# A change to a kernel

A Trainium2 kernel in Tile. Each change is traced through the code before it is run; then its result is given, and at the end why.

## The inputs

From the reference program:

~~~python
D_MODEL = 1024
BATCH = 1
SEQ = 512
DEPTH = 1
CHUNK = 64
N_MEM = 256
EPS = 1e-6
NEG_INF = -1e30
N_NORMS = 6
BRANCH_DIM = D_MODEL // 2
N_BRANCH = 3
HEAD_DIM = 64
A_Q_HEADS = BRANCH_DIM // HEAD_DIM
A_KV_HEADS = 2
A_GROUP = A_Q_HEADS // A_KV_HEADS
A_Q_DIM = A_Q_HEADS * HEAD_DIM
A_KV_DIM = A_KV_HEADS * HEAD_DIM
WINDOW = 128
WINDOW_CHUNKS = WINDOW // CHUNK
ATT_BLOCK = 128
SGU_CHUNK = 128
SGU_GROUPS = 4
SGU_DIM = BRANCH_DIM
SGU_GROUP_DIM = SGU_DIM // SGU_GROUPS
POOL_WINDOWS = (2, 4, 8, 16)
POOL_GROUPS = 4
POOL_DIM = BRANCH_DIM
POOL_GROUP_DIM = POOL_DIM // POOL_GROUPS
IN_SIZES = (A_Q_DIM, A_KV_DIM, A_KV_DIM, SGU_DIM, SGU_DIM, POOL_DIM, N_BRANCH * D_MODEL)
IN_DIM = A_Q_DIM + 2 * A_KV_DIM + 2 * SGU_DIM + POOL_DIM + N_BRANCH * D_MODEL
MEM_HEADS = 4
MEM_HEAD_DIM = 128
MEM_DIM = MEM_HEADS * MEM_HEAD_DIM
D_FF = 4 * D_MODEL
kernel_name = "hybrid_gated_parallel_streaming_trunk"
_drawn_inputs = setup_inputs
def setup_inputs(seed: int = 0) -> dict:
    key = jax.random.key(seed)
    ks = jax.random.split(key, 20)
    f32 = jnp.float32
    def dense(k, shape, fan_in):
        return jax.random.normal(k, shape, f32) * (fan_in ** -0.5)
    return {
        "x": jax.random.normal(ks[0], (BATCH, SEQ, D_MODEL), f32),
        "mem": jax.random.normal(ks[1], (BATCH, N_MEM, D_MODEL), f32),
        "g_norm": 1.0 + 0.1 * jax.random.normal(ks[2], (DEPTH, N_NORMS, D_MODEL), f32),
        "g_mem": 1.0 + 0.1 * jax.random.normal(ks[3], (DEPTH, D_MODEL), f32),
        "w_in": dense(ks[4], (DEPTH, D_MODEL, IN_DIM), D_MODEL),
        "attn_sinks": 0.5 * jax.random.normal(ks[5], (DEPTH, A_Q_HEADS), f32),
        "w_spatial": dense(ks[6], (DEPTH, SGU_GROUPS, SGU_CHUNK, SGU_CHUNK), SGU_CHUNK),
        "b_spatial": 1.0 + 0.1 * jax.random.normal(ks[7], (DEPTH, SGU_GROUPS, SGU_CHUNK), f32),
        "g_sgu": 1.0 + 0.1 * jax.random.normal(ks[8], (DEPTH, SGU_DIM), f32),
        "w_pool": dense(ks[9], (DEPTH, POOL_GROUPS, POOL_GROUP_DIM, POOL_GROUP_DIM), POOL_GROUP_DIM),
        "pool_scale": 1.0 + 0.1 * jax.random.normal(ks[10], (DEPTH, POOL_DIM), f32),
        "w_branch": dense(ks[11], (DEPTH, N_BRANCH, BRANCH_DIM, D_MODEL), BRANCH_DIM),
        "w_out": dense(ks[12], (DEPTH, D_MODEL, D_MODEL), D_MODEL),
        "w_q_mem": dense(ks[13], (DEPTH, D_MODEL, MEM_DIM), D_MODEL),
        "w_kv_mem": dense(ks[14], (DEPTH, D_MODEL, 2 * MEM_DIM), D_MODEL),
        "w_o_mem": dense(ks[15], (DEPTH, MEM_DIM, D_MODEL), MEM_DIM),
        "w_up": dense(ks[16], (DEPTH, D_MODEL, D_FF), D_MODEL),
        "w_down": dense(ks[17], (DEPTH, D_FF, D_MODEL), D_FF),
    }
def setup_inputs(seed=0):
    import zlib
    import numpy as np
    out = dict(_drawn_inputs(seed))
    spreads = {}
    factors = {'attn_sinks': 23.983}
    for name, (base, spread) in spreads.items():
        noise = np.random.default_rng([zlib.crc32(name.encode()), seed]).standard_normal(out[name].shape)
        drawn = base * np.exp(spread * noise) if base else spread * noise
        out[name] = __import__('jax').numpy.asarray(drawn.astype(out[name].dtype))
    for name, factor in factors.items():
        out[name] = (out[name] * factor).astype(out[name].dtype)
    return out
~~~

## The kernel

This version passes the check below.

~~~python
import math
from contextlib import ExitStack
import numpy as np
import concourse.bass as bass
import concourse.tile as tile
from concourse import mybir
from concourse._compat import with_exitstack
F32 = mybir.dt.float32
F32R = mybir.dt.float32r
AF = mybir.ActivationFunctionType
ALU = mybir.AluOpType
AX = mybir.AxisListType
P = 128
D = 1024
S = 512
NT = S // P
KD = D // P
HALF = 256
M = 256
EPS = 1e-6
NEG = -8e30
NSLOT, NHALF, NBIG = 45, 9, 8
WARM = 8
LAG = 2
FILL0 = 2
AHEAD = 4
NU0 = 2
UPK, UP0 = 4, 6
T_Q = 0
T_K = T_Q + 4
T_V = T_K + 1
T_SV = T_V + 1
T_SU = T_SV + 4
T_PC = T_SU + 4
T_GATE = T_PC + 4
T_BR = T_GATE + 24
T_OUT = T_BR + 12
T_QM = T_OUT + 8
T_KM = T_QM + 4
T_VM = T_KM + 4
T_OM = T_VM + 4
T_UP = T_OM + 4
T_DN = T_UP + 32
START = (T_K, T_V, T_Q)
N_W = T_DN + 32
C_ID, C_MA, C_M0, C_RC = 0, 128, 384, 640
C_N = 656
V_G, V_GM, V_PS = 0, 48, 56
V_N = 60
@with_exitstack
def trunk(ctx: ExitStack, tc: tile.TileContext, xT, memT, wst, cst, vec, rows, wsp, wpl, out):
    nc = tc.nc
    per = ctx.enter_context(tc.tile_pool(name="per", bufs=1))
    wp = ctx.enter_context(tc.tile_pool(name="wp", bufs=1))
    sl = ctx.enter_context(tc.tile_pool(name="sl", bufs=1))
    pp = ctx.enter_context(tc.tile_pool(name="pp", bufs=8, space=bass.MemoryType.PSUM))
    cs = per.tile([P, C_N], F32, name="cs")
    vc = per.tile([P, V_N], F32, name="vc")
    ident = cs[:, C_ID:C_ID + P]
    ones = per.tile([P, 1], F32, name="ones")
    mhalf = per.tile([P, 4], F32, name="mhalf")
    nc.vector.memset(ones, 1.0)
    nc.vector.memset(mhalf, -0.5)
    def slot(name, dt=F32, shape=None):
        return sl.tile(shape or [P, S], dt, name=name, tag="slot", bufs=NSLOT)
    def half(name):
        return sl.tile([P, HALF], F32, name=name, tag="half", bufs=NHALF)
    def tiny(name):
        return sl.tile([P, 4], F32, name=name, tag=name, bufs=3)
    def pair(name, shape=None):
        return slot(name + "h", F32R, shape), slot(name + "l", F32R, shape)
    def bank(name="ps"):
        return pp.tile([P, 512], F32, name=name, tag="ps")
    keep = tc.keep_in_program_order
    def mm(*args, **kw):
        keep(nc.tensor.matmul(*args, **kw))
    def turn(o, i):
        keep(nc.tensor.transpose(o, i, ident))
    wdma = {}
    def wtiles(i):
        return [wp.tile([P, 1024], dt, name=f"w{c}{i}", tag=f"w{c}", bufs=n)
                for c, dt, n in (("raw", F32, 2), ("hi", F32R, 8), ("lo", F32R, 8))]
    def wtile(i, fence=()):
        raw, hi, lo = wtiles(i)
        wdma[i] = nc.sync.dma_start(raw, wst[i]).ins
        with ExitStack() as c:
            for ins in fence:
                c.enter_context(tc.issue_after(ins))
            split(hi, lo, raw)
        return hi, lo
    def after(i, dst, src):
        with tc.issue_after(wdma[i]):
            nc.sync.dma_start(dst, src)
    def free(ins):
        return ins
    def split(hi, lo, src, order=free):
        return (order(nc.scalar.copy(hi, src)).ins,
                order(nc.vector.tensor_tensor(lo, src, hi.bitcast(F32), op=ALU.subtract)).ins)
    def split_scaled(hi, lo, src, g, order=free):
        order(nc.scalar.activation(hi, src, AF.Identity, scale=g))
        order(nc.vector.scalar_tensor_tensor(lo, src, g, hi.bitcast(F32), op0=ALU.mult, op1=ALU.subtract))
    def mm3(o, a, b, first, last):
        mm(o, lhsT=a[0], rhs=b[0], start=first, stop=False)
        mm(o, lhsT=a[0], rhs=b[1], start=False, stop=False)
        mm(o, lhsT=a[1], rhs=b[0], start=False, stop=last)
    def blk(w, j, n=P):
        return tuple(z[:, j * n:(j + 1) * n] for z in w)
    def cut(act, lo, hi):
        return tuple(z[:, lo:hi] for z in act)
    def halfcut(hf):
        return hf * HALF, (hf + 1) * HALF
    def gemm(w, act, j0, nk, ps, lo=0, hi=S):
        for k in range(nk):
            mm3(ps, blk(w, j0 + k), cut(act[k], lo, hi), k == 0, k == nk - 1)
    def sqacc(sacc, src, first, n, eng=None, order=free):
        if first:
            order(nc.scalar.activation(sacc, src, AF.Square))
        else:
            sq = half("sq") if n == HALF else slot("sq")
            order(nc.scalar.activation(sq, src, AF.Square))
            order((eng or nc.vector).tensor_tensor(sacc, sacc, sq, op=ALU.add))
    class Rstd:
        def __init__(self, sacc, n, dim=D):
            self.t = n // P
            ps = bank()
            for i in range(self.t):
                mm(ps[:, i:i + 1], lhsT=sacc[:, i * P:(i + 1) * P], rhs=ones, start=True, stop=True)
            ms, self.rs = tiny("ms"), sl.tile([P, 4], F32, name="rs", tag="rs", bufs=4)
            nc.vector.tensor_scalar(ms[:, :self.t], ps[:, :self.t], 1.0 / dim, EPS, op0=ALU.mult, op1=ALU.add)
            nc.gpsimd.tensor_tensor(self.rs[:, :self.t], ms[:, :self.t], mhalf[:, :self.t], op=ALU.pow)
        def spread(self):
            ps = bank()
            for i in range(self.t):
                mm(ps[:, i * P:(i + 1) * P], lhsT=self.rs[:, i:i + 1].broadcast_to([P, P]), rhs=ident,
                   start=True, stop=True)
            return ps[:, :self.t * P]
        def copied(self):
            n = self.t * P
            t = half("rb") if n == HALF else slot("rb")
            self.end = nc.vector.tensor_copy(t, self.spread()).ins
            return t
    mg = []
    with ExitStack() as c1:
        a = c1.enter_context(tc.tile_pool(name="a", bufs=1))
        warm, ps = slot("warm"), bank()
        nc.vector.memset(warm, 0.0)
        nc.scalar.activation(warm[:, P:2 * P], warm[:, :P], AF.Identity)
        for _ in range(WARM):
            mm(ps[:, :P], lhsT=warm[:, :P], rhs=warm[:, :P], start=True, stop=True)
        x0 = [slot(f"x0_{k}") for k in range(KD)]
        xg = [pair(f"xg{k}") for k in range(KD)]
        sink = a.tile([P, 8], F32, name="sink", tag="sink")
        nc.sync.dma_start(vc, vec)
        raw = {i: wtiles(START[i]) for i in range(3)}
        order = [("x", 0), ("w", 0, 0), ("w", 1, 0), ("x", 1), ("x", 2), ("x", 3), ("w", 0, 1), ("w", 1, 1), ("x", 4),
                 ("x", 5), ("x", 6), ("x", 7)]
        for o in order:
            if o[0] == "x":
                nc.sync.dma_start(x0[o[1]], xT[o[1] * P:(o[1] + 1) * P, :])
            else:
                c = slice(o[2] * 512, (o[2] + 1) * 512)
                nc.sync.dma_start(raw[o[1]][0][:, c], wst[START[o[1]], :, c])
        nc.sync.dma_start(raw[2][0], wst[START[2]])
        nc.sync.dma_start(cs, cst)
        nc.sync.dma_start(sink, rows[0:1, 0:8].broadcast_to([P, 8]))
        for o in order:
            if o[0] == "x":
                split_scaled(*xg[o[1]], x0[o[1]], vc[:, V_G + o[1]:V_G + o[1] + 1], keep)
            else:
                c = slice(o[2] * 512, (o[2] + 1) * 512)
                r, h, l = raw[o[1]]
                split(h[:, c], l[:, c], r[:, c], keep)
        sacc = slot("sacc")
        for k in range(KD):
            if k == 3:
                split(*raw[2][1:], raw[2][0], keep)
            sqacc(sacc, x0[k], k == 0, S, order=keep)
        def block(i, w=None, fence=()):
            ps = bank()
            gemm(w or wtile(i, fence), xg, 0, KD, ps)
            return ps
        def scaled(ps, name):
            t = slot(name)
            nc.vector.tensor_tensor(t, ps, rb0, op=ALU.mult)
            return t
        pk, pv = bank(), bank()
        for k in range(KD):
            for ps, w in ((pk, raw[0][1:]), (pv, raw[1][1:])):
                mm3(ps, blk(w, k), xg[k], k == 0, k == KD - 1)
        pq = [block(T_Q, raw[2][1:])]
        r0 = Rstd(sacc, S)
        pq.append(block(T_Q + 1))
        rb0 = r0.copied()
        vs = scaled(pv, "vs")
        kk = pair("k")
        split(*kk, scaled(pk, "ks"))
        vh, vl = pair("v", [P, NT, P])
        q = []
        for b in range(4):
            if b > 1:
                pq.append(block(T_Q + b))
            q.append(pair(f"q{b}"))
            qend = split(*q[b], scaled(pq[b], f"qs{b}"))
        def quad(name, dt=F32R):
            return a.tile([P, 4, S], dt, name=name, tag="y", bufs=4)
        yah, yal = quad("yah"), quad("yal")
        nsink = a.tile([P, 8], F32, name="nsink", tag="nsink")
        with tc.issue_after(r0.end):
            nc.vector.tensor_scalar_mul(nsink, sink, -1.0)
        units = [(n, h) for n in range(NT) for h in range(2)]
        prob, ptr, exps, ends, stats, maxed = {}, {}, [], {}, {}, {}
        def scores(i):
            n, h = units[i]
            r = slice(h * 64, (h + 1) * 64)
            ks = max(n - 1, 0) * P
            mo = C_MA if n else C_M0
            mask = cs[:, mo:mo + 256].unsqueeze(1).broadcast_to([P, 2, 256])
            prob[i] = [slot(f"s{i}{bp}", F32, [P, 2, 256]) for bp in range(2)]
            mx, ng, es, den, rd = (tiny(z) for z in ("mx", "ng", "es", "den", "rd"))
            for bp in range(2):
                ps = bank()
                for j in range(2):
                    b = 2 * bp + j
                    mm3(ps[:, j * 256:(j + 1) * 256], tuple(z[r, n * P:(n + 1) * P] for z in q[b]),
                        tuple(z[r, ks:ks + 256] for z in kk), True, True)
                nc.vector.tensor_tensor(prob[i][bp], ps.rearrange("p (j k) -> p j k", j=2), mask, op=ALU.add)
                nc.vector.tensor_reduce(mx[:, 2 * bp:2 * bp + 2], prob[i][bp], op=ALU.max, axis=AX.X)
            sk = sink[:, 4 * h:4 * h + 4]
            nc.vector.scalar_tensor_tensor(ng, mx, -0.125, nsink[:, 4 * h:4 * h + 4], op0=ALU.mult, op1=ALU.min)
            maxed[i] = nc.vector.tensor_tensor(es, sk, ng, op=ALU.add).ins
            for b in range(4):
                s = prob[i][b // 2][:, b % 2, :]
                nc.scalar.activation(s, s, AF.Exp, bias=ng[:, b:b + 1], scale=0.125, accum_out=den[:, b:b + 1])
            exps.append(nc.scalar.activation(es, es, AF.Exp).ins)
            stats[i] = es, den, rd
        def normalised(i):
            es, den, rd = stats[i]
            with tc.issue_after(maxed[min(i + 1, len(units) - 1)]):
                nc.vector.tensor_tensor(den, den, es, op=ALU.add)
                nc.vector.reciprocal(rd, den)
                for bp in range(2):
                    s = prob[i][bp]
                    nc.vector.tensor_tensor(s, s, rd[:, 2 * bp:2 * bp + 2].unsqueeze(2).broadcast_to([P, 2, 256]),
                                            op=ALU.mult)
        def turned(i):
            n, h = units[i]
            ptr[i] = []
            for kb in range(2 if n else 1):
                pt = bank()
                for b in range(4):
                    turn(pt[:, b * P:(b + 1) * P], prob[i][b // 2][:, b % 2, kb * P:(kb + 1) * P])
                ptr[i].append(pair(f"t{i}{kb}"))
                ends[i] = split(*ptr[i][kb], pt)
        def mixed(i):
            n, h = units[i]
            r = slice(h * 64, (h + 1) * 64)
            ks = max(n - 1, 0)
            po = bank()
            nb = len(ptr[i])
            for kb in range(nb):
                mm3(po, (vh[:, ks + kb, :], vl[:, ks + kb, :]), ptr[i][kb], kb == 0, kb == nb - 1)
            po4 = po[r].rearrange("p (b i) -> p b i", b=4)
            split(yah[r, :, n * P:(n + 1) * P], yal[r, :, n * P:(n + 1) * P], po4)
        def fence(j):
            i = j - FILL0 - AHEAD
            if i >= 0:
                return exps[min(i, len(exps) - 1)], maxed[min(i, len(exps) - 1)]
            return qend if j > 1 else (r0.end,)
        ssv = a.tile([P, NT], F32, name="ssv", tag="ssv")
        vn, wsv = [], []
        def vgate(t):
            if not wsv:
                wsv.extend(wtile(T_SV + i, fence(8 + NU0 + i)) for i in range(4))
            ps = bank()
            for k in range(KD):
                mm3(ps, cut(xg[k], t * P, (t + 1) * P), blk(wsv[k // 2], k % 2, 512), k == 0, k == KD - 1)
            vn.append(ps)
        def vgelu(t):
            gv = slot(f"gv{t}")
            nc.scalar.activation(gv, vn[t], AF.Gelu_apprx_tanh, scale=r0.rs[:, t:t + 1])
            nc.scalar.activation(slot("sq"), gv, AF.Square, accum_out=ssv[:, t:t + 1])
            vn[t] = gv
        u = {}
        def ugate(g):
            u[g] = scaled(block(T_SU + g, None, fence(8 + g)), f"u{g}")
        def ugelu(g):
            nc.scalar.activation(u[g], u[g], AF.Gelu_apprx_tanh)
        sg0 = [quad("sg0a", F32), quad("sg0b", F32)]
        def gate0(d):
            nc.vector.tensor_tensor(sg0[d // 4][:, d % 4, :], block(T_GATE + d, None, fence(d)), rb0, op=ALU.mult)
        fill = [lambda d=d: gate0(d) for d in range(KD)] + [lambda g=g: ugate(g) for g in range(NU0)] + [
            lambda t=t: vgate(t) for t in range(NT)]
        for i in range(len(units) + LAG):
            if i == 0:
                for _ in range(FILL0):
                    fill.pop(0)()
            if i < len(units):
                scores(i)
            if 1 <= i <= len(units):
                normalised(i - 1)
            if i >= LAG:
                turned(i - LAG)
            fill.pop(0)()
            if i == 0:
                pt = bank()
                for n in range(NT):
                    turn(pt[:, n * P:(n + 1) * P], vs[:, n * P:(n + 1) * P])
                split(vh, vl, pt.rearrange("p (n c) -> p n c", n=NT))
            if i >= LAG:
                mixed(i - LAG)
        while fill:
            fill.pop(0)()
        with tc.issue_after(exps[-1]):
            for t in range(NT):
                vgelu(t)
            for g in range(NU0):
                ugelu(g)
        with tc.issue_after(ends[len(units) - 1][0]):
            for i in range(2):
                nc.scalar.activation(sg0[i], sg0[i], AF.Sigmoid)
        bsp, gsg = slot("bsp", F32, [P, 4, P]), slot("gsg")
        wsT, wpool = slot("wsT", F32, [P, 4, P]), slot("wpool", F32, [P, 4, P])
        after(T_SV, gsg, rows[0:1, 520:1032].broadcast_to([P, 512]))
        after(T_SV, wsT, wsp)
        after(T_SV, bsp.rearrange("p g i -> p (g i)"), rows[0:1, 8:520].broadcast_to([P, 512]))
        nc.gpsimd.memset(wsT[64:128, :, 0:64], 0.0)
        msv, rsv = tiny("msv"), tiny("rsv")
        nc.vector.tensor_scalar(msv, ssv, 1.0 / 512, EPS, op0=ALU.mult, op1=ALU.add)
        nc.gpsimd.tensor_tensor(rsv, msv, mhalf, op=ALU.pow)
        for t in range(NT):
            nc.vector.scalar_tensor_tensor(vn[t], vn[t], rsv[:, t:t + 1], gsg, op0=ALU.mult, op1=ALU.mult)
        acc = {}
        def branch(n, y, sg):
            for d in range(KD):
                if d % 2 == 0:
                    w = wtile(T_BR + n * 4 + d // 2)
                ps = bank()
                gemm(w, y, 4 * (d % 2), 4, ps)
                if n == 0:
                    acc[d] = slot(f"acc{d}")
                    nc.vector.tensor_tensor(acc[d], sg[d], ps, op=ALU.mult)
                else:
                    nc.vector.tensor_tensor(sg[d], sg[d], ps, op=ALU.mult)
                    nc.vector.tensor_tensor(acc[d], acc[d], sg[d], op=ALU.add)
                if n == 2:
                    mg.append(pair(f"mg{d}"))
                    split(*mg[d], acc[d])
        def each(y):
            return [tuple(z[:, b, :] for z in y) for b in range(4)]
        branch(0, each((yah, yal)), [sg0[d // 4][:, d % 4, :] for d in range(KD)])
        yb = quad("ybh"), quad("ybl")
        yc = quad("ych"), quad("ycl")
        pl = {}
        def spatial(g):
            ps = bank()
            for n in range(NT):
                mm(ps[:, n * P:(n + 1) * P], lhsT=vn[n][:, g * P:(g + 1) * P], rhs=wsT[:, g, :], start=True, stop=True)
            t = slot(f"sp{g}")
            nc.vector.tensor_tensor(t.rearrange("p (n i) -> p n i", n=NT), ps.rearrange("p (n i) -> p n i", n=NT),
                                    bsp[:, g:g + 1, :].broadcast_to([P, NT, P]), op=ALU.add)
            nc.vector.tensor_tensor(t, t, u[g], op=ALU.mult)
            split(*each(yb)[g], t)
        def window(g):
            w = 2 << g
            c = cur = scaled(block(T_PC + g), f"c{g}")
            step = 1
            while step < w:
                nx = slot(f"c{g}_{step}")
                nc.vector.tensor_tensor(nx[:, step:], cur[:, step:], cur[:, :S - step], op=ALU.add)
                nc.scalar.copy(nx[:, :step], cur[:, :step])
                cur = nx
                step *= 2
            pl[g] = slot(f"pl{g}")
            nc.vector.tensor_tensor(cur[:, :w], cur[:, :w], cs[:, C_RC:C_RC + w], op=ALU.mult)
            nc.vector.tensor_tensor(pl[g][:, :w], cur[:, :w], c[:, :w], op=ALU.subtract)
            nc.vector.scalar_tensor_tensor(pl[g][:, w:], cur[:, w:], 1.0 / w, c[:, w:], op0=ALU.mult,
                                           op1=ALU.subtract)
        def pooled(g):
            ps = bank()
            mm(ps, lhsT=wpool[:, g, :], rhs=pl[g], start=True, stop=True)
            split_scaled(*each(yc)[g], ps, vc[:, V_PS + g:V_PS + g + 1])
        sg = []
        def gate(n, d):
            t = scaled(block(T_GATE + n * KD + d), f"sg{n}{d}")
            nc.scalar.activation(t, t, AF.Sigmoid)
            sg.append(t)
        for g in range(4):
            if g >= NU0:
                ugate(g)
                ugelu(g)
            if g > 0:
                spatial(g - 1)
        after(T_SU + 3, wpool, wpl)
        window(0)
        spatial(3)
        window(1)
        window(2)
        pooled(0)
        window(3)
        pooled(1)
        for d in range(KD):
            gate(1, d)
            if d in (0, 2):
                pooled(2 + d // 2)
        branch(1, each(yb), sg[:KD])
        for d in range(KD):
            gate(2, d)
        branch(2, each(yc), sg[KD:])
    x = [slot(f"x{k}") for k in range(KD)]
    for k in range(KD):
        after(T_BR + 9, x[k], xT[k * P:(k + 1) * P, :])
    def gvec(i, k):
        return vc[:, V_G + i * KD + k:V_G + i * KD + k + 1]
    class Boundary:
        def __init__(self, big, w0, act, nk, gi, xg):
            self.big, self.w0, self.act, self.nk, self.gi, self.xg = big, w0, act, nk, gi, xg
            self.ws, self.yg, self.sa, self.sb, self.r, self.rb, self.rx = ({} for _ in range(7))
        def block(self, hf, d0, d1):
            nk, per = self.nk, KD // self.nk
            for d in range(d0, d1):
                if hf == 0 and d % per == 0:
                    self.ws[d // per] = wtile(self.w0 + d // per)
                if d == 0:
                    self.sa[hf] = half("sa")
                if d % 4 == 0:
                    self.yg[hf, d // 4] = self.big(f"yg{hf}{d}")
            pss = {d: bank() for d in range(d0, d1)}
            for ks in ((0, nk - 1), (nk - 1, nk)):
                for d in range(d0, d1):
                    for k in range(*ks):
                        mm3(pss[d][:, :HALF], blk(self.ws[d // per], (d % per) * nk + k),
                            cut(self.act[k], *halfcut(hf)), k == 0, k == nk - 1)
            for d in range(d0, d1):
                ps = pss[d][:, :HALF]
                sqacc(self.sa[hf], ps, d == 0, HALF)
                nc.scalar.activation(self.yg[hf, d // 4][:, d % 4, :], ps, AF.Identity, scale=gvec(self.gi, d))
        def gemm(self, hf, d0=0, d1=KD):
            for d in range(d0, d1, 2):
                self.block(hf, d, d + 2)
        def sums(self, hf):
            self.r[hf] = Rstd(self.sa[hf], HALF)
        def norm(self, hf, d0=0, d1=KD):
            lo, hi = halfcut(hf)
            if d0 == 0:
                self.rb[hf] = self.r[hf].spread()
                self.sb[hf] = half("sb")
            rb = self.rb[hf]
            for d in range(d0, d1):
                yg, xs = self.yg[hf, d // 4][:, d % 4, :], x[d][:, lo:hi]
                nc.vector.tensor_tensor(yg, yg, rb, op=ALU.mult)
                nc.vector.tensor_tensor(xs, xs, yg, op=ALU.add)
                split_scaled(*cut(self.xg[d], lo, hi), xs, gvec(self.gi + 1, d))
                sqacc(self.sb[hf], xs, d == 0, HALF, nc.gpsimd)
        def xsums(self, hf):
            self.rx[hf] = Rstd(self.sb[hf], HALF)
    with ExitStack() as c2:
        m = c2.enter_context(tc.tile_pool(name="m", bufs=1))
        def big(name, dt=F32):
            return m.tile([P, 4, HALF], dt, name=name, tag="big", bufs=NBIG)
        ssm = half("ssm")
        mh = [(big(f"mh{i}", F32R), big(f"ml{i}", F32R)) for i in range(2)]
        mx = [tuple(z[:, k % 4, :] for z in mh[k // 4]) for k in range(KD)]
        for k in range(KD):
            t = half(f"mt{k}")
            after(T_BR + 9, t, memT[k * P:(k + 1) * P, :])
            split_scaled(*mx[k], t, vc[:, V_GM + k:V_GM + k + 1])
            sqacc(ssm, t, k == 0, M, nc.gpsimd)
        xm = [pair(f"xm{k}") for k in range(KD)]
        first = Boundary(big, T_OUT, mg, KD, 1, xm)
        first.gemm(0)
        first.gemm(1, 0, 2)
        first.sums(0)
        first.gemm(1, 2, 4)
        first.norm(0, 0, 4)
        rm = Rstd(ssm, M)
        first.gemm(1, 4, 6)
        first.norm(0, 4, 8)
        first.gemm(1, 6, 8)
        rbm = rm.copied()
        qm = [pair(f"qm{h}") for h in range(4)]
        wqm, rbx = [wtile(T_QM + h) for h in range(4)], {}
        def qsplit(hf, h, ps):
            t = half("qt")
            nc.vector.tensor_tensor(t, ps[:, :HALF], rbx[hf], op=ALU.mult)
            split(*cut(qm[h], *halfcut(hf)), t)
        pss = [bank() for _ in range(4)]
        for k in range(KD):
            for h in range(4):
                mm3(pss[h][:, :HALF], blk(wqm[h], k), cut(xm[k], 0, HALF), k == 0, k == KD - 1)
            if k == 1:
                first.sums(1)
            if k == 2:
                first.xsums(0)
            if k == 4:
                first.norm(1)
        rbx[0] = first.rx[0].copied()
        for h in range(4):
            qsplit(0, h, pss[h])
        km = [pair(f"km{h}", [P, 2, M]) for h in range(2)]
        def keys(h):
            ps = bank()
            gemm(wtile(T_KM + h), mx, 0, KD, ps[:, :M], 0, M)
            t = half("kt")
            nc.vector.tensor_tensor(t, ps[:, :M], rbm, op=ALU.mult)
            split(*(z[:, h % 2, :] for z in km[h // 2]), t)
        def queries(h):
            ps = bank()
            gemm(wqm[h], xm, 0, KD, ps[:, :HALF], HALF, S)
            if h == 0:
                rbx[1] = first.rx[1].copied()
            qsplit(1, h, ps)
        vm, wvm = [pair(f"vm{t}") for t in range(2)], []
        pvm = {}
        def values(t, k0, k1):
            if not wvm:
                wvm.extend(wtile(T_VM + i) for i in range(4))
            if k0 == 0:
                pvm[t] = bank()
            for k in range(k0, k1):
                mm3(pvm[t], cut(mx[k], t * P, (t + 1) * P), blk(wvm[k // 2], k % 2, 512), k == 0, k == KD - 1)
            if k1 == KD:
                split_scaled(*vm[t], pvm[t], rm.rs[:, t:t + 1])
        sc = 1.0 / math.sqrt(128.0)
        om = [pair(f"om{h}") for h in range(4)]
        sx, ptm, omend = {}, {}, {}
        def mscores(t):
            sx[t] = [bank() for _ in range(2)]
            for h in range(4):
                mm3(sx[t][h // 2][:, h % 2 * 256:(h % 2 + 1) * 256], cut(qm[h], t * P, (t + 1) * P),
                    tuple(z[:, h % 2, :] for z in km[h // 2]), True, True)
        def softmax(t):
            ng, den, rd = tiny("ng"), tiny("den"), tiny("rd")
            for hp in range(2):
                ps = sx[t][hp].rearrange("p (j k) -> p j k", j=2)
                hs = slice(2 * hp, 2 * hp + 2)
                s = sx[t][hp] = slot(f"sx{t}{hp}", F32, [P, 2, 256])
                nc.vector.tensor_reduce(ng[:, hs], ps, op=ALU.max, axis=AX.X)
                nc.vector.tensor_scalar_mul(ng[:, hs], ng[:, hs], -sc)
                for j in range(2):
                    h = 2 * hp + j
                    nc.scalar.activation(s[:, j, :], ps[:, j, :], AF.Exp, bias=ng[:, h:h + 1], scale=sc,
                                         accum_out=den[:, h:h + 1])
                nc.vector.reciprocal(rd[:, hs], den[:, hs])
                nc.vector.tensor_tensor(s, s, rd[:, hs].unsqueeze(2).broadcast_to([P, 2, 256]), op=ALU.mult)
        def mturned(t):
            hf, tt = divmod(t, 2)
            if tt == 0:
                ptm[hf] = [(big(f"pmh{hf}{kb}", F32R), big(f"pml{hf}{kb}", F32R)) for kb in range(2)]
            for kb in range(2):
                pt = bank()
                for h in range(4):
                    turn(pt[:, h * P:(h + 1) * P], sx[t][h // 2][:, h % 2, kb * P:(kb + 1) * P])
                split(*(z[:, :, tt * P:(tt + 1) * P] for z in ptm[hf][kb]), pt.rearrange("p (h i) -> p h i", h=4))
        def mmixed(hf):
            for h in range(4):
                po = bank()
                for kb in range(2):
                    mm3(po[:, :HALF], cut(vm[kb], h * P, (h + 1) * P), tuple(z[:, h, :] for z in ptm[hf][kb]),
                        kb == 0, kb == 1)
                omend[hf] = split(*cut(om[h], *halfcut(hf)), po[:, :HALF])
        xf = [pair(f"xf{k}") for k in range(KD)]
        second = Boundary(big, T_OM, om, 4, 3, xf)
        for h in range(4):
            keys(h)
            if h == 2:
                first.xsums(1)
        queries(0)
        queries(1)
        mscores(0)
        softmax(0)
        queries(2)
        queries(3)
        mscores(1)
        softmax(1)
        values(0, 0, 8)
        mturned(0)
        values(1, 0, 4)
        mturned(1)
        values(1, 4, 8)
        mscores(2)
        mmixed(0)
        softmax(2)
        mscores(3)
        softmax(3)
        second.gemm(0, 0, 4)
        mturned(2)
        second.gemm(0, 4, 6)
        mturned(3)
        second.gemm(0, 6, 8)
        mmixed(1)
        second.sums(0)
        second.gemm(1, 0, 2)
        second.norm(0, 0, 1)
        for d in range(2, KD, 2):
            second.gemm(1, d, d + 2)
            second.norm(0, d - 1, d + 1)
        second.norm(0, 7, 8)
        rel, rbf = {}, {}
    with ExitStack() as c3:
        f = c3.enter_context(tc.tile_pool(name="f", bufs=1))
        def relu2(ps, i, lo, hi):
            if i not in rel:
                rel[i] = pair(f"r{i}")
            z = slot("z")
            n = hi - lo
            for hf in range(lo // HALF, hi // HALF):
                o = hf * HALF - lo
                nc.vector.tensor_tensor(z[:, o:o + HALF], ps[:, o:o + HALF], rbf[hf], op=ALU.mult)
            nc.vector.scalar_tensor_tensor(z[:, :n], z[:, :n], 0.0, z[:, :n], op0=ALU.max, op1=ALU.mult)
            split(*cut(rel[i], lo, hi), z[:, :n])
        wup = [wtile(T_UP + i, omend[0 if i < 2 else 1]) for i in range(UP0)]
        pss = [bank() for _ in range(UPK)]
        for k in range(KD):
            for j in range(UPK):
                mm3(pss[j][:, :HALF], blk(wup[j], k), cut(xf[k], 0, HALF), k == 0, k == KD - 1)
            if k == 2:
                second.sums(1)
            if k == 3:
                second.xsums(0)
            if k == 4:
                second.norm(1)
        for j in range(UPK, UP0):
            pss.append(bank())
            gemm(wup[j], xf, 0, KD, pss[j][:, :HALF], 0, HALF)
            if j == UPK:
                rbf[0] = second.rx[0].copied()
                for i in range(UPK):
                    relu2(pss[i], i, 0, HALF)
            relu2(pss[j], j, 0, HALF)
        for j in range(UP0):
            ps = bank()
            gemm(wup[j], xf, 0, KD, ps[:, :HALF], HALF, S)
            if j == 0:
                second.xsums(1)
            if j == 1:
                rbf[1] = second.rx[1].copied()
                relu2(ps0, 0, HALF, S)
            if j > 0:
                relu2(ps, j, HALF, S)
            ps0 = ps
        def up(i0, i1):
            for i in range(i0, i1):
                ps = bank()
                gemm(wtile(T_UP + i), xf, 0, KD, ps)
                relu2(ps, i, 0, S)
        xt = [f.tile([P, D], F32, name=f"xt{t}") for t in range(NT)]
        ya = [f.tile([P, D], F32, name=f"ya{t}") for t in range(NT)]
        gy = [slot(f"gy{c}") for c in range(2)]
        def xturned(t):
            for c in range(2):
                pt = bank()
                for j in range(4):
                    turn(pt[:, j * P:(j + 1) * P], x[4 * c + j][:, t * P:(t + 1) * P])
                nc.scalar.copy(xt[t][:, c * 512:(c + 1) * 512], pt)
        def down(g, end=False):
            act = [rel[4 * g + k] for k in range(4)]
            ws = [wtile(T_DN + 4 * g + k) for k in range(4)]
            for t in range(NT):
                parts, ms = [], None
                for lo, hi in ((0, 512), (512, 768), (768, 1024)) if end and t == NT - 1 else ((0, 512), (512, 1024)):
                    n, yv = hi - lo, ya[t][:, lo:hi]
                    ps = bank()[:, :n]
                    for k in range(4):
                        mm3(ps, cut(act[k], t * P, (t + 1) * P), cut(ws[k], lo, hi), k == 0, k == 3)
                    if g == 0:
                        nc.scalar.copy(yv, ps)
                    else:
                        nc.vector.tensor_tensor(yv, yv, ps, op=ALU.add)
                    if end:
                        s2, m2 = tiny("s2")[:, 0:1], tiny("m2")[:, 0:1]
                        nc.scalar.activation(slot("sq")[:, :n], yv, AF.Square, scale=1.0 / 32, accum_out=s2)
                        yg = slot("yg")[:, :n]
                        nc.vector.tensor_tensor(yg, yv, gy[lo // 512][:, lo % 512:lo % 512 + n], op=ALU.mult)
                        if ms is None:
                            nc.vector.tensor_scalar_add(m2, s2, EPS)
                        else:
                            nc.vector.tensor_tensor(m2, s2, ms, op=ALU.add)
                        parts.append((lo, hi, yg))
                        ms = m2
                if end:
                    rs = tiny("rst")[:, 0:1]
                    nc.gpsimd.tensor_tensor(rs, ms, mhalf[:, 0:1], op=ALU.pow)
                    for lo, hi, yg in parts:
                        nc.vector.scalar_tensor_tensor(ya[t][:, lo:hi], yg, rs, xt[t][:, lo:hi], op0=ALU.mult,
                                                       op1=ALU.add)
                        if hi % 512 == 0:
                            c = slice(hi - 512, hi)
                            nc.sync.dma_start(out[t * P:(t + 1) * P, c], ya[t][:, c])
        up(UP0, 8)
        for c in range(2):
            after(T_UP + 7, gy[c], rows[0:1, 1032 + c * 512:1032 + (c + 1) * 512].broadcast_to([P, 512]))
        for g in range(8):
            down(g, g == 7)
            if g < 6:
                up(8 + 4 * g, 12 + 4 * g)
            if 1 <= g <= 4:
                xturned(g - 1)
def _stationary(w, cols):
    k = w.shape[0] // P
    return [np.ascontiguousarray(w[:, c].reshape(k, P, P).transpose(1, 0, 2)).reshape(P, k * P) for c in cols]
def _stream(w_in, w_branch, w_out, w_q_mem, w_kv_mem, w_o_mem, w_up, w_down):
    r = np.arange
    blocks = lambda o, n: [r(o + i * P, o + (i + 1) * P) for i in range(n)]
    heads = [np.concatenate([r(b * 64, b * 64 + 64), r((4 + b) * 64, (4 + b) * 64 + 64)]) for b in range(4)]
    moving = lambda w: [np.ascontiguousarray(w[2 * i * P:2 * (i + 1) * P].reshape(2, P, 512).transpose(1, 0, 2))
                        .reshape(P, 1024) for i in range(4)]
    pairs = lambda t: [np.concatenate(t[i:i + 2], axis=1) for i in range(0, len(t), 2)]
    t = _stationary(w_in, heads + blocks(512, 2))
    t += moving(w_in[:, 1280:1792])
    t += _stationary(w_in, blocks(768, 4))
    t += _stationary(w_in, blocks(1792, 4))
    t += _stationary(w_in, blocks(2304, 24))
    for n in range(3):
        wb = w_branch[n]
        if n == 0:
            wb = wb[np.concatenate(heads)]
        t += pairs(_stationary(wb, blocks(0, 8)))
    t += _stationary(w_out, blocks(0, 8))
    t += _stationary(w_q_mem, blocks(0, 4))
    t += _stationary(w_kv_mem, blocks(0, 4))
    t += moving(w_kv_mem[:, 512:])
    t += pairs(_stationary(w_o_mem, blocks(0, 8)))
    t += _stationary(w_up, blocks(0, 32))
    t += [w_down[i * P:(i + 1) * P] for i in range(32)]
    return np.stack(t)
def _constants():
    c = np.zeros((P, C_N), np.float32)
    c[:, C_ID:C_ID + P] = np.eye(P)
    q = np.arange(P)[:, None] // 64
    k = np.arange(256)[None, :] // 64
    c[:, C_MA:C_MA + 256] = np.where((k <= q + 2) & (k >= q), 0.0, NEG)
    c[:, C_M0:C_M0 + 256] = np.where(k <= q, 0.0, NEG)
    c[:, C_RC:C_RC + 16] = 1.0 / (np.arange(16) + 1.0)
    return c
def kernel(**inputs):
    import concourse.bacc as bacc
    from concourse.bass_utils import run_bass_kernel_spmd
    v = {k: np.asarray(a) for k, a in inputs.items()}
    cols = lambda a: a.reshape(-1, P).T
    w = {k: v[k][0] for k in ("w_in", "w_branch", "w_out", "w_q_mem", "w_kv_mem", "w_o_mem", "w_up", "w_down")}
    arrays = {
        "xT": np.ascontiguousarray(v["x"][0].T),
        "memT": np.ascontiguousarray(v["mem"][0].T),
        "wst": _stream(**w),
        "cst": _constants(),
        "vec": np.ascontiguousarray(np.concatenate(
            [cols(v["g_norm"][0]), cols(v["g_mem"][0]), cols(v["pool_scale"][0])], axis=1)),
        "rows": np.concatenate([v["attn_sinks"][0], v["b_spatial"][0].reshape(-1), v["g_sgu"][0],
                                v["g_norm"][0, 5]])[None, :],
        "wsp": np.ascontiguousarray(v["w_spatial"][0].transpose(2, 0, 1)),
        "wpl": np.ascontiguousarray(v["w_pool"][0].transpose(1, 0, 2)),
    }
    nc = bacc.Bacc("TRN2", target_bir_lowering=False, num_devices=1)
    args = [nc.dram_tensor(k, a.shape, mybir.dt.from_np(a.dtype), kind="ExternalInput").ap()
            for k, a in arrays.items()]
    args.append(nc.dram_tensor("out", (S, D), F32, kind="ExternalOutput").ap())
    with tile.TileContext(nc) as tc:
        trunk(tc, *args)
    r = run_bass_kernel_spmd(nc, [arrays], core_ids=[0])
    return r.results[0]["out"][None]
~~~

## The check

Each version is built for the chip and then run in the instruction-level simulator with its race detector on. The run must end, and the outputs must be finite and agree with the reference within bounds. A version can fail by a data race, a semaphore race, a deadlock, NaN or inf, wrong values, a read of memory that it has not written, or a refusal by the build. The simulator fills memory that was never written with NaN and refuses most reads of bytes that still belong to an earlier tile. Tile gives a tile its slot at its first write; tiles of one tag take their slots in the order in which the code first writes them, while other ready work may be reordered; a deadlock over slots is found when the kernel is built.

## Change 1, to the kernel above

~~~diff
--- before.py
+++ after.py
@@ -19,13 +19,14 @@
 M = 256
 EPS = 1e-6
 NEG = -8e30
-NSLOT, NHALF, NBIG = 45, 9, 8
+NSLOT, NHALF, NBIG = 29, 9, 8
 WARM = 8
 LAG = 2
 FILL0 = 2
 AHEAD = 4
 NU0 = 2
 UPK, UP0 = 4, 6
+NPAIR = 4
 T_Q = 0
 T_K = T_Q + 4
 T_V = T_K + 1
@@ -69,6 +70,8 @@
         return sl.tile([P, 4], F32, name=name, tag=name, bufs=3)
     def pair(name, shape=None):
         return slot(name + "h", F32R, shape), slot(name + "l", F32R, shape)
+    def pair_of(pool, name):
+        return tuple(pool.tile([P, S], F32R, name=name + z, tag="act", bufs=2 * KD) for z in "hl")
     def bank(name="ps"):
         return pp.tile([P, 512], F32, name=name, tag="ps")
     keep = tc.keep_in_program_order
@@ -148,7 +151,7 @@
         for _ in range(WARM):
             mm(ps[:, :P], lhsT=warm[:, :P], rhs=warm[:, :P], start=True, stop=True)
         x0 = [slot(f"x0_{k}") for k in range(KD)]
-        xg = [pair(f"xg{k}") for k in range(KD)]
+        xg = [pair_of(a, f"xg{k}") for k in range(KD)]
         sink = a.tile([P, 8], F32, name="sink", tag="sink")
         nc.sync.dma_start(vc, vec)
         raw = {i: wtiles(START[i]) for i in range(3)}
@@ -465,7 +468,7 @@
             after(T_BR + 9, t, memT[k * P:(k + 1) * P, :])
             split_scaled(*mx[k], t, vc[:, V_GM + k:V_GM + k + 1])
             sqacc(ssm, t, k == 0, M, nc.gpsimd)
-        xm = [pair(f"xm{k}") for k in range(KD)]
+        xm = [pair_of(m, f"xm{k}") for k in range(KD)]
         first = Boundary(big, T_OUT, mg, KD, 1, xm)
         first.gemm(0)
         first.gemm(1, 0, 2)
@@ -595,19 +598,17 @@
             second.gemm(1, d, d + 2)
             second.norm(0, d - 1, d + 1)
         second.norm(0, 7, 8)
-        rel, rbf = {}, {}
     with ExitStack() as c3:
         f = c3.enter_context(tc.tile_pool(name="f", bufs=1))
+        dr = c3.enter_context(tc.tile_pool(name="dr", bufs=1, space=bass.MemoryType.DRAM))
+        rel = {}
         def relu2(ps, i, lo, hi):
-            if i not in rel:
-                rel[i] = pair(f"r{i}")
-            z = slot("z")
-            n = hi - lo
-            for hf in range(lo // HALF, hi // HALF):
-                o = hf * HALF - lo
-                nc.vector.tensor_tensor(z[:, o:o + HALF], ps[:, o:o + HALF], rbf[hf], op=ALU.mult)
-            nc.vector.scalar_tensor_tensor(z[:, :n], z[:, :n], 0.0, z[:, :n], op0=ALU.max, op1=ALU.mult)
-            split(*cut(rel[i], lo, hi), z[:, :n])
+            g, a, j = i // 8, i % 8 // 4, i % 4
+            if (g, a) not in rel:
+                rel[g, a] = f.tile([P, NPAIR, S], F32, name=f"r{g}{a}", tag="r", bufs=2)
+            z = rel[g, a][:, j, lo:hi]
+            nc.scalar.activation(z, ps[:, :hi - lo], AF.Relu)
+            nc.scalar.activation(z, z, AF.Square)
         wup = [wtile(T_UP + i, omend[0 if i < 2 else 1]) for i in range(UP0)]
         pss = [bank() for _ in range(UPK)]
         for k in range(KD):
@@ -619,82 +620,173 @@
                 second.xsums(0)
             if k == 4:
                 second.norm(1)
+        for i in range(UPK):
+            relu2(pss[i], i, 0, HALF)
         for j in range(UPK, UP0):
-            pss.append(bank())
-            gemm(wup[j], xf, 0, KD, pss[j][:, :HALF], 0, HALF)
-            if j == UPK:
-                rbf[0] = second.rx[0].copied()
-                for i in range(UPK):
-                    relu2(pss[i], i, 0, HALF)
-            relu2(pss[j], j, 0, HALF)
+            ps = bank()
+            gemm(wup[j], xf, 0, KD, ps[:, :HALF], 0, HALF)
+            relu2(ps, j, 0, HALF)
         for j in range(UP0):
             ps = bank()
             gemm(wup[j], xf, 0, KD, ps[:, :HALF], HALF, S)
             if j == 0:
                 second.xsums(1)
-            if j == 1:
-                rbf[1] = second.rx[1].copied()
-                relu2(ps0, 0, HALF, S)
-            if j > 0:
-                relu2(ps, j, HALF, S)
-            ps0 = ps
+            relu2(ps, j, HALF, S)
+        rq = [per.tile([P, 4], F32, name=f"rq{hf}") for hf in range(2)]
+        rq32 = [per.tile([P, 4], F32, name=f"rqs{hf}") for hf in range(2)]
+        for hf in range(2):
+            r = second.rx[hf].rs[:, :2]
+            nc.vector.tensor_tensor(rq[hf][:, :2], r, r, op=ALU.mult)
+            nc.vector.tensor_scalar_mul(rq32[hf][:, :2], rq[hf][:, :2], 1.0 / 32)
         def up(i0, i1):
             for i in range(i0, i1):
                 ps = bank()
                 gemm(wtile(T_UP + i), xf, 0, KD, ps)
                 relu2(ps, i, 0, S)
-        xt = [f.tile([P, D], F32, name=f"xt{t}") for t in range(NT)]
-        ya = [f.tile([P, D], F32, name=f"ya{t}") for t in range(NT)]
-        gy = [slot(f"gy{c}") for c in range(2)]
+        xd = dr.tile([S, D], F32, name="xd")
+        def whole(name):
+            return f.tile([P, 1024], F32, name=name, tag="q", bufs=8)
         def xturned(t):
+            xs = whole(f"xs{t}")
             for c in range(2):
                 pt = bank()
                 for j in range(4):
                     turn(pt[:, j * P:(j + 1) * P], x[4 * c + j][:, t * P:(t + 1) * P])
-                nc.scalar.copy(xt[t][:, c * 512:(c + 1) * 512], pt)
+                nc.scalar.copy(xs[:, c * 512:(c + 1) * 512], pt)
+            nc.sync.dma_start(xd[t * P:(t + 1) * P, :], xs)
+        ORDER = (1, 7, 5, 6, 4, 3, 2)
+        acc = {}
+        gy = []
+        def sub(o, p, q):
+            nc.vector.tensor_tensor(o, p, q, op=ALU.subtract)
+        def add(o, p, q):
+            nc.vector.tensor_tensor(o, p, q, op=ALU.add)
         def down(g, end=False):
-            act = [rel[4 * g + k] for k in range(4)]
-            ws = [wtile(T_DN + 4 * g + k) for k in range(4)]
-            for t in range(NT):
-                parts, ms = [], None
-                for lo, hi in ((0, 512), (512, 768), (768, 1024)) if end and t == NT - 1 else ((0, 512), (512, 1024)):
-                    n, yv = hi - lo, ya[t][:, lo:hi]
-                    ps = bank()[:, :n]
-                    for k in range(4):
-                        mm3(ps, cut(act[k], t * P, (t + 1) * P), cut(ws[k], lo, hi), k == 0, k == 3)
+            q = {}
+            for n, ab in enumerate(((0, 0), (0, 1), (1, 1), (1, 0))):
+                for pp in range(2):
+                    i = T_DN + 8 * g + 2 * n + pp
+                    q[ab, pp] = whole(f"q{ab[0]}{ab[1]}")
+                    wdma[i] = nc.sync.dma_start(q[ab, pp], wst[i]).ins
+            ra, rb = rel[g, 0], rel[g, 1]
+            a0, a1 = ra[:, :, :HALF], ra[:, :, HALF:]
+            b0, b1 = rb[:, :, :HALF], rb[:, :, HALF:]
+            s1, s3 = (f.tile([P, NPAIR, HALF], F32, name=z, tag="s", bufs=2) for z in ("sx", "sy"))
+            def ready(i):
+                if i == 7:
+                    sub(s3, a0, a1)
+                    for pp in range(2):
+                        sub(q[(0, 0), pp], q[(0, 1), pp], q[(0, 0), pp])
+                        sub(q[(0, 1), pp], q[(1, 1), pp], q[(0, 1), pp])
+                if i == 5:
+                    add(s1, a1, b1)
+                if i == 6:
+                    sub(s1, s1, a0)
+                    for pp in range(2):
+                        sub(q[(0, 0), pp], q[(1, 1), pp], q[(0, 0), pp])
+                if i == 4:
+                    for pp in range(2):
+                        sub(q[(0, 0), pp], q[(0, 0), pp], q[(1, 0), pp])
+                if i == 3:
+                    sub(s1, b0, s1)
+                first = {1: a0, 2: b0, 3: s1, 4: b1, 5: s1, 6: s1, 7: s3}[i]
+                second = {1: (0, 0), 2: (1, 0), 3: (1, 1), 4: (0, 0), 5: (0, 0), 6: (0, 0), 7: (0, 1)}[i]
+                act = tuple(wp.tile([P, NPAIR, HALF], F32R, name=f"a{z}{i}", tag=f"w{z}", bufs=8) for z in ("hi", "lo"))
+                split(*act, first)
+                ws = []
+                for pp in range(2):
+                    w = tuple(wp.tile([P, 1024], F32R, name=f"b{z}{i}", tag=f"w{z}", bufs=8) for z in ("hi", "lo"))
+                    split(*w, q[second, pp])
+                    ws.append(w)
+                return act, ws
+            def product(i, act, ws, tb, lo=0, hi=512):
+                ps = bank()[:, :hi - lo]
+                for j in range(NPAIR):
+                    mm3(ps, tuple(z[:, j, tb * P:(tb + 1) * P] for z in act),
+                        cut(ws[j // 2], j % 2 * 512 + lo, j % 2 * 512 + hi), j == 0, j == NPAIR - 1)
+                return ps
+            for i in ORDER:
+                act, ws = ready(i)
+                for tb in range(2):
                     if g == 0:
-                        nc.scalar.copy(yv, ps)
-                    else:
-                        nc.vector.tensor_tensor(yv, yv, ps, op=ALU.add)
+                        acc[i, tb] = (slot(f"m{i}{tb}") if i not in (1, 7) else
+                                      f.tile([P, S], F32, name=f"m{i}{tb}", tag="m", bufs=4))
+                        nc.scalar.copy(acc[i, tb], product(i, act, ws, tb))
+                        continue
+                    if end and i == 2 and tb == 1:
+                        for lo, hi in ((0, 256), (256, 512)):
+                            z = acc[i, tb][:, lo:hi]
+                            add(z, z, product(i, act, ws, tb, lo, hi))
+                            rows_of(0, tb, 0, lo, hi)
+                        finish(0, tb)
+                        continue
+                    z = acc[i, tb]
+                    ps = product(i, act, ws, tb)
+                    (sub if end and i == 4 else add)(z, z, ps)
                     if end:
-                        s2, m2 = tiny("s2")[:, 0:1], tiny("m2")[:, 0:1]
-                        nc.scalar.activation(slot("sq")[:, :n], yv, AF.Square, scale=1.0 / 32, accum_out=s2)
-                        yg = slot("yg")[:, :n]
-                        nc.vector.tensor_tensor(yg, yv, gy[lo // 512][:, lo % 512:lo % 512 + n], op=ALU.mult)
-                        if ms is None:
-                            nc.vector.tensor_scalar_add(m2, s2, EPS)
-                        else:
-                            nc.vector.tensor_tensor(m2, s2, ms, op=ALU.add)
-                        parts.append((lo, hi, yg))
-                        ms = m2
-                if end:
-                    rs = tiny("rst")[:, 0:1]
-                    nc.gpsimd.tensor_tensor(rs, ms, mhalf[:, 0:1], op=ALU.pow)
-                    for lo, hi, yg in parts:
-                        nc.vector.scalar_tensor_tensor(ya[t][:, lo:hi], yg, rs, xt[t][:, lo:hi], op0=ALU.mult,
-                                                       op1=ALU.add)
-                        if hi % 512 == 0:
-                            c = slice(hi - 512, hi)
-                            nc.sync.dma_start(out[t * P:(t + 1) * P, c], ya[t][:, c])
+                        combine(i, tb)
+        def combine(i, tb):
+            p = {n: acc[n, tb] for n in ORDER}
+            if i == 1:
+                add(p[2], p[2], p[1])
+                add(p[6], p[6], p[1])
+            if i == 6:
+                add(p[7], p[7], p[6])
+                sub(p[4], p[7], p[4])
+                add(p[7], p[7], p[5])
+                rows_of(1, tb, 1, 0, 512)
+                add(p[5], p[5], p[6])
+                add(p[3], p[3], p[5])
+            if i == 4:
+                rows_of(1, tb, 0, 0, 512)
+                finish(1, tb)
+            if i == 3:
+                rows_of(0, tb, 1, 0, 512)
+            if i == 2:
+                rows_of(0, tb, 0, 0, 512)
+                finish(0, tb)
+        RESULT = {(0, 0): 2, (0, 1): 3, (1, 0): 4, (1, 1): 7}
+        state = {}
+        def rows_of(hf, tb, c, lo, hi):
+            y = acc[RESULT[hf, c], tb][:, lo:hi]
+            s2, m2 = tiny("s2")[:, 0:1], tiny("m2")[:, 0:1]
+            nc.scalar.activation(slot("sq")[:, :hi - lo], y, AF.Square, scale=rq32[hf][:, tb:tb + 1], accum_out=s2)
+            yg = slot("yg")[:, :hi - lo]
+            nc.vector.tensor_tensor(yg, y, gy[c][:, lo:hi], op=ALU.mult)
+            ms, parts = state.get((hf, tb), (None, []))
+            if ms is None:
+                nc.vector.tensor_scalar_add(m2, s2, EPS)
+            else:
+                add(m2, s2, ms)
+            state[hf, tb] = m2, parts + [(c, lo, hi, yg)]
+        xt = {}
+        def finish(hf, tb):
+            t = 2 * hf + tb
+            ms, parts = state[hf, tb]
+            rs, rr = tiny("rst")[:, 0:1], tiny("rr")[:, 0:1]
+            nc.gpsimd.tensor_tensor(rs, ms, mhalf[:, 0:1], op=ALU.pow)
+            nc.vector.tensor_tensor(rr, rs, rq[hf][:, tb:tb + 1], op=ALU.mult)
+            for c, lo, hi, yg in parts:
+                y = acc[RESULT[hf, c], tb]
+                nc.vector.scalar_tensor_tensor(y[:, lo:hi], yg, rr, xt[t][:, c * 512 + lo:c * 512 + hi],
+                                               op0=ALU.mult, op1=ALU.add)
+                if hi == 512:
+                    nc.sync.dma_start(out[t * P:(t + 1) * P, c * 512:(c + 1) * 512], y)
         up(UP0, 8)
-        for c in range(2):
-            after(T_UP + 7, gy[c], rows[0:1, 1032 + c * 512:1032 + (c + 1) * 512].broadcast_to([P, 512]))
-        for g in range(8):
-            down(g, g == 7)
-            if g < 6:
-                up(8 + 4 * g, 12 + 4 * g)
-            if 1 <= g <= 4:
-                xturned(g - 1)
+        for t in range(NT):
+            xturned(t)
+        for g in range(4):
+            if g == 3:
+                gy.extend(slot(f"gy{c}") for c in range(2))
+                for c in range(2):
+                    after(T_UP + 31, gy[c], rows[0:1, 1032 + c * 512:1032 + (c + 1) * 512].broadcast_to([P, 512]))
+                for t in range(NT):
+                    for c in range(2):
+                        xt[t] = xt.get(t) or whole(f"xt{t}")
+                    after(T_UP + 31, xt[t], xd[t * P:(t + 1) * P, :])
+            down(g, g == 3)
+            if g < 3:
+                up(8 + 8 * g, 16 + 8 * g)
 def _stationary(w, cols):
     k = w.shape[0] // P
     return [np.ascontiguousarray(w[:, c].reshape(k, P, P).transpose(1, 0, 2)).reshape(P, k * P) for c in cols]
@@ -721,7 +813,11 @@
     t += moving(w_kv_mem[:, 512:])
     t += pairs(_stationary(w_o_mem, blocks(0, 8)))
     t += _stationary(w_up, blocks(0, 32))
-    t += [w_down[i * P:(i + 1) * P] for i in range(32)]
+    for g in range(4):
+        for a, b in ((0, 0), (0, 1), (1, 1), (1, 0)):
+            for pp in range(2):
+                ks = [8 * g + 4 * a + 2 * pp + j for j in range(2)]
+                t.append(np.concatenate([w_down[k * P:(k + 1) * P, b * 512:(b + 1) * 512] for k in ks], axis=1))
     return np.stack(t)
 def _constants():
     c = np.zeros((P, C_N), np.float32)
~~~

### Trace

1. The diff, hunk by hunk.
 - Constants: `NSLOT` goes from 45 to 29, and `NPAIR = 4` is new.
 - `pair_of`: tag `act`, 16 buffers of 2 KiB, in a caller's pool.
 - `xg` moves from tag `slot` to pool `a`, and `xm` to pool `m`.
 - `relu2`: writes `rel[g, a]`, shape [P, 4, 512], tag `r`, 2 buffers. It applies Relu then Square without `rbf`, so the row factor moves to the end.
 - First up-projections: the same PE work with `relu2` moved; `rq` and `rq32` are new in `per`.
 - `xturned`: goes through `whole` tiles (tag `q`, 8 buffers of 4 KiB) to a DRAM tile `xd`.
 - `down`: a seven-product block scheme on tags `q`, `s`, `whi`, `wlo`, `m` and `slot`.
 - `combine`, `rows_of`, `finish`: the output stage.
 - Main loop: four `down` calls; `xt` is read back from `xd` before the last.
 - `_stream`: `w_down` is repacked in quadrants.

2. Does it fit? In bytes per partition, with small tiles taken as 32 B: `per` is about 2624+256+32+32+128 = 3072. `wp` is 8192+32768+32768 = 73728. `sl` is 59392+9216, plus 12 small tags × 3 × 32 = 1152, plus `rs` 128, giving 69888. Pool `a` is 32768+32768+96 = 65632. The sum is 212320, against 208 KiB = 212992. `m` is 32768+32768 = 65536. `f` is `r` 16384 + `q` 32768 + `s` 8192 + `m` 8192 = 65536. Both are under `a`, so it fits. The Trainium skill's SBUF page gives the 208 KiB figure only as approximate. The sum before the change was only some 224 B smaller.

3. Do 29 slots starve the first phase? `xg` held 16 of the 45 from the start until `gate(2, 7)`, so the other tiles had 29 there as well. Afterwards, `branch(2, ...)` starts with 8 `acc` and 8 `sg`. By d=7 it holds 16 `mg` plus one of each, 18. Then `mg` 16 and `x` 8 make 24. No shortage.

4. Second phase. `x` 8, `qm` 8 and `km` 4 make 20; `sx` for t=0 and t=1 makes 24, and `vm` 28. `mturned(0)` and `mturned(1)` give back 4, leaving 24. `mmixed(0)` writes `om`, 8 tiles, and 24+8 = 32 exceeds 29. Is that a cycle? The stalled tile is `om[2]` low. `mscores(3)` is the last reader of `qm` and `km`, and needs only two banks. `mscores(2)` holds 2 banks and `mmixed(0)` at most 4, so 2+4+2 = 8 are enough. Its run returns 12 slots and `om` continues. Later `x` 8, `om` 8 and `xf0..4` 10 make 26 before `second.gemm(1, 6, 8)` ends the reads of `om`. The suspicion closes on that bank count.

5. Third phase start. `second.norm(1)` still reads `yg` of pool `m` after `c2` closes. The `r` tiles of `f` may overlay those bytes. `relu2` is now traced after the k loop holding `second.norm(1)`, whose PE work (`sums`, `spread`) precedes the later gemms. The four held banks plus three small ones make 7, so `norm(1)` can finish and release the bytes.

6. `slot` in the third phase: `x` 8 and `xf` 16 make 24. `x` ends with `xturned`, called for all four t before `down(0)`. The ten `m{i}{tb}` slots give 16+10 = 26. `xf` ends with `up(24, 32)`, before `gy`, `sq` and `yg`. No shortage.

7. Tag `q`, 8 buffers, in trace order: `xs0..3`, then 8 tiles for each of `down(0)`, `down(1)`, `down(2)`; then `xt0..3`, then 8 for `down(3)`. For g=0 the `xs` tiles die after their DMA to `xd`, and the eight `q` tiles fill the tag exactly. For g=1 and g=2 the eight of the previous g die at its last product (i=2 reads `(1, 0)`), so the next eight obtain their slots.

8. g=3 by hand. `after(T_UP + 31, xt[t], xd[t * P:(t + 1) * P, :])` writes four `whole` tiles before `down(g, g == 3)` is traced. First writes of one tag keep code order, so `xt0..3` take 4 of the 8 slots. `down(3)` then starts DMAs in the order (0,0), (0,1), (1,1), (1,0), two tiles each. `q00` ×2 and `q01` ×2 take the remaining 4. `q11` is the ninth tile and needs a release.

9. Can any of those eight be released first?
 - `xt[t]` is read only in `finish`, by `nc.vector.scalar_tensor_tensor(y[:, lo:hi], yg, rr, xt[t][...` . `finish(1, tb)` is called at i=4 and `finish(0, tb)` at i=2.
 - Product 1 needs only `a0` and `q00`, so it runs, but `q00` is read again under i=7, 5, 6 and 4.
 - At i=7, `sub(q[(0, 1), pp], q[(1, 1), pp], q[(0, 1), pp])` needs `q11`; the `q01` tile is read by that sub and by product 7.
 So `q00` and `q01` cannot die before `q11` is written, and `xt` cannot die before i=4, which follows from `q11` too (`sub(q[(0, 0), pp], q[(1, 1), pp], ...` at i=6). `q11` waits for one of these tiles. That is a cycle.

10. Could `xt` be later? Its DMA has only an edge to `wdma[T_UP + 31]` and the read of `xd`, both satisfiable; the tag order puts it ahead of `q` of g=3 anyway. Does `xt.get(t) or whole(...)` change the count? At c=0 `get` returns None and one tile is made; at c=1 it is reused if a tile object is truthy. A second, falsy case would only replace the tile before its write, so four written tiles remain. Peak demand is 4+6 = 10 at the sub of i=7, against 8.

11. Remaining places. `wdma[T_UP + 31]` is set by `up(24, 32)` at g=2. `rq` is written after `second.xsums(1)`. The PSUM reads of `relu2` and of the `acc` updates take one PSUM operand each, on ScalarE or VectorE, which the Trainium skill's PSUM page allows. `pp` in `down` is local, while `bank` keeps the pool. `rel[g + 1, *]` is first written after `down(g)` is traced, so two `r` buffers suffice. No earlier refusal shows in the printed lines.

12. Weighing: the slot cycle on tag `q` in the last `down` holds on every schedule, because each holder of the eight slots has a reader that depends on `q11`. The build's slot scheduling should meet it before any simulation of values. The tight space sum is the lesser risk. The expected outcome is a deadlock found at build.

Verdict before the run: it deadlocks (chance of passing: 4 in 100).

### Result

The version deadlocked.

~~~text
DeadlockException: Deadlock detected!
Tile q11_6948 (needed by I-6949, InstDMACopy from kernel.py::670) is waiting for a slot of tag 'q' of pool 'f' (bufs=8); all of that tag's slots are held by q00_6940, q00_6942, q01_6944, q01_6946, xt0_6932, xt1_6934, xt2_6936, xt3_6938.
If the tiles on a line above must be live at the same time, raise bufs= for their tag or give some of them another tag.
  line 853, in kernel: with tile.TileContext(nc) as tc:
~~~

## Trying a fix

Steps 8 and 9 found it. The message's `q11_6948` is the ninth `q` tile; its eight holders are `q00` twice, `q01` twice and `xt0` to `xt3`. The repair first writes each `xt` pair only where a pair of `q` tiles has had its last read.

~~~diff
--- before.py
+++ after.py
@@ -708,4 +708,8 @@
             for i in ORDER:
                 act, ws = ready(i)
+                if end and i in (7, 4):
+                    for t in ((2, 3) if i == 7 else (0, 1)):
+                        xt[t] = whole(f"xt{t}")
+                        after(T_UP + 31, xt[t], xd[t * P:(t + 1) * P, :])
                 for tb in range(2):
                     if g == 0:
@@ -781,8 +785,4 @@
                 for c in range(2):
                     after(T_UP + 31, gy[c], rows[0:1, 1032 + c * 512:1032 + (c + 1) * 512].broadcast_to([P, 512]))
-                for t in range(NT):
-                    for c in range(2):
-                        xt[t] = xt.get(t) or whole(f"xt{t}")
-                    after(T_UP + 31, xt[t], xd[t * P:(t + 1) * P, :])
             down(g, g == 3)
             if g < 3:
~~~

All eight `q` tiles of the last `down` now come first. After `ready(7)` both `q01` tiles are dead and serve `xt2`, `xt3`, read at i=4; after `ready(4)` both `q00` tiles are dead and serve `xt0`, `xt1`, read at i=2. Demand stays at 8 and no byte is added. The seven products recombine correctly on paper. The remaining risk is a hidden fault in the round trip through `xd` or the rounding of the block scheme. Chance of passing: 85 in 100.

The patched version passed the check.

The run confirms that the kernel now builds and that values, the `xd` round trip and rounding pass the check; the patched version was not run on a chip. The patch cures the fault and keeps the seven-product scheme. It gives up the early `xt` loads: `xt2` and `xt3` wait for the `q01` slots, `xt0` and `xt1` for the `q00` slots. It is one repair and not the only possible one: the message also names more buffers or another tag, and neither was tried.

## Why change 1 failed

The rule is the statement on slots and first writes under "The check": tiles of one tag take their slots in the order in which the code first writes them, and a waiting tile needs an earlier one's last use to be over. A cycle closes when the last use of every holder depends on the waiting tile.

Before the change there was no tag `q`. Each `xt` tile had a name, and so a tag, of its own in pool `f`, and `down` took its weights through `wtile`, so neither could hold the other's slot. The patch puts each pair of loads behind the last read of a pair of `q` tiles and before the `finish` that needs it, which cures the fault for the check.

On a chip. The build stops while the instructions are being ordered, so no program exists and nothing reaches a chip.

The trace in hindsight. The forecast was right, by the true cause. Steps 8 and 9 decided it.

Step 1 is false in "the same PE work": the two `copied()` calls that filled `rbf` are gone, and with each of them the two matmuls of its `spread`.

Step 7 is false in "the eight of the previous g die at its last product": only the two `q10` last until i=2; `q01` is last read by the `split` of i=7, `q00` by that of i=4, `q11` by that of i=3.

Step 9 is false in "by product 7": `product` reads the split copies, and the `split` in `ready(7)` reads `q01`.

The cycle does not depend on any of these. The other counts, 212320 bytes and 10 tiles against 8 among them, recount the same. The patched version settles that the space sum and the slot counts of steps 3 to 6 build.

To carry over. When tiles are added to a tag with a fixed number of buffers, or their first writes are moved, list the tag's tiles in order of first write. For each tile that finds all slots held, check that some holder's last use can run without that tile; it may stand later in the code, as `mscores(3)` does in step 4.
